# Start-up phase of the hybrid layer kernel: load queues and instruction order while x and the first weight block are split into high and low parts

A Trainium2 kernel in Tile, reviewed for correctness before it was run.

## The reference

~~~python
import math
import jax, jax.numpy as jnp
from jax import lax
import numpy as np
D_MODEL = 1024
BATCH = 1
SEQ = 512
DEPTH = 1
D_MIX = D_MODEL
HEAD_DIM = 64
D_POOL = D_MIX // 4
D_CONV = D_MIX // 4
D_NSA = D_MIX // 2
N_POOL_GROUPS = 4
POOL_GROUP = D_POOL // N_POOL_GROUPS
POOL_WINDOWS = (2, 4, 8, 16)
CONV_WIDTH = 3
N_HEADS = D_NSA // HEAD_DIM
N_KV = 2
GROUP = N_HEADS // N_KV
D_KV = N_KV * HEAD_DIM
CMP_BLOCK = 32
CMP_STRIDE = 16
CMP_HIDDEN = 128
SLC_BLOCK = 64
N_SELECT = 16
N_LOCAL = 2
WINDOW = 512
Q_BLOCK = 128
N_BUCKETS = 32
MAX_DISTANCE = 128
ALPHA = (2 * DEPTH) ** 0.25
BETA = (8 * DEPTH) ** -0.25
LN_EPS = 1e-5
NEG = -1e30
FORCED = 1e9
PROJ_SIZES = (D_POOL, D_POOL,
              D_CONV, D_CONV, D_CONV, D_CONV,
              D_NSA, D_KV, D_KV, D_KV, D_KV, D_KV, D_KV, 3 * N_HEADS, D_NSA)
D_PROJ = sum(PROJ_SIZES)
kernel_name = 'hymba_pool_conv_nsa_deepnorm'
def layer_norm(x, g, b):
    xf = x.astype(jnp.float32)
    mu = jnp.mean(xf, axis=-1, keepdims=True)
    var = jnp.mean(jnp.square(xf - mu), axis=-1, keepdims=True)
    return ((xf - mu) * lax.rsqrt(var + LN_EPS) * g + b).astype(x.dtype)
def rel_bucket(dist):
    n = jnp.maximum(dist, 0)
    max_exact = N_BUCKETS // 2
    nf = jnp.maximum(n, 1).astype(jnp.float32)
    large = max_exact + (jnp.log(nf / max_exact) / math.log(MAX_DISTANCE / max_exact)
                         * (N_BUCKETS - max_exact)).astype(jnp.int32)
    large = jnp.minimum(large, N_BUCKETS - 1)
    return jnp.where(n < max_exact, n, large)
def pool_mixer(v, w_grp, scale):
    B_, T, _ = v.shape
    vf = v.astype(jnp.float32)
    cs = jnp.pad(jnp.cumsum(vf, axis=1), ((0, 0), (1, 0), (0, 0)))
    pos = jnp.arange(T)
    outs = []
    for gi, w in enumerate(POOL_WINDOWS):
        sl = slice(gi * POOL_GROUP, (gi + 1) * POOL_GROUP)
        start = jnp.maximum(pos + 1 - w, 0)
        cnt = (pos + 1 - start).astype(jnp.float32)[None, :, None]
        outs.append((cs[:, 1:, sl] - cs[:, start, sl]) / cnt - vf[..., sl])
    p = jnp.stack(outs, axis=2)
    y = jnp.einsum('btgc,gcd->btgd', p, w_grp).reshape(B_, T, D_POOL)
    return (y * scale).astype(v.dtype)
def short_conv_mixer(b, c, xin, conv_w):
    u = c * xin
    T = u.shape[1]
    up = jnp.pad(u, ((0, 0), (CONV_WIDTH - 1, 0), (0, 0)))
    y = sum(conv_w[k] * up[:, k:k + T] for k in range(CONV_WIDTH))
    return b * y
def compress(kv, pe, w1, w2):
    B_, T = kv.shape[:2]
    n_cmp = (T - CMP_BLOCK) // CMP_STRIDE + 1
    idx = jnp.arange(n_cmp)[:, None] * CMP_STRIDE + jnp.arange(CMP_BLOCK)[None, :]
    blk = kv[:, idx] + pe[None, None, :, None, :]
    blk = jnp.moveaxis(blk, 3, 2).reshape(B_, n_cmp, N_KV, CMP_BLOCK * HEAD_DIM)
    out = jax.nn.silu(blk @ w1) @ w2
    return out.transpose(0, 2, 1, 3)
def nsa_mixer(q, k_cmp, v_cmp, k_slc, v_slc, k_win, v_win, gates,
              pe_k, w1_k, w2_k, pe_v, w1_v, w2_v, rel_bias):
    B_, T = q.shape[:2]
    f32 = jnp.float32
    n_cmp = (T - CMP_BLOCK) // CMP_STRIDE + 1
    n_slc = T // SLC_BLOCK
    n_qb = T // Q_BLOCK
    k_sel = min(N_SELECT, n_slc)
    heads = lambda a: a.reshape(B_, T, N_KV, HEAD_DIM)
    kc = compress(heads(k_cmp), pe_k, w1_k, w2_k).astype(f32)
    vc = compress(heads(v_cmp), pe_v, w1_v, w2_v).astype(f32)
    ksb = heads(k_slc).transpose(0, 2, 1, 3).reshape(B_, N_KV, n_slc, SLC_BLOCK, HEAD_DIM)
    vsb = heads(v_slc).transpose(0, 2, 1, 3).reshape(B_, N_KV, n_slc, SLC_BLOCK, HEAD_DIM)
    pad = ((0, 0), (0, 0), (WINDOW, 0), (0, 0))
    kwp = jnp.pad(heads(k_win).transpose(0, 2, 1, 3), pad)
    vwp = jnp.pad(heads(v_win).transpose(0, 2, 1, 3), pad)
    qbl = q.reshape(B_, n_qb, Q_BLOCK, N_KV, GROUP, HEAD_DIM).transpose(1, 0, 3, 4, 2, 5)
    gbl = gates.reshape(B_, n_qb, Q_BLOCK, N_KV, GROUP, 3).transpose(1, 0, 3, 4, 2, 5)
    rel_gr = rel_bias.T.reshape(N_KV, GROUP, N_BUCKETS).astype(f32)
    cstart = np.arange(n_cmp)[:, None] * CMP_STRIDE
    sstart = np.arange(n_slc)[None, :] * SLC_BLOCK
    overlap = np.clip(np.minimum(cstart + CMP_BLOCK, sstart + SLC_BLOCK) - np.maximum(cstart, sstart), 0, None)
    ov = jnp.asarray(overlap / CMP_STRIDE, dtype=f32)
    cmp_end = jnp.arange(n_cmp) * CMP_STRIDE + CMP_BLOCK - 1
    slc_idx = jnp.arange(n_slc)
    bi = jnp.arange(B_)[:, None, None, None]
    gi = jnp.arange(N_KV)[None, :, None, None]
    g5 = jnp.arange(N_KV)[None, :, None, None, None]
    r5 = jnp.arange(GROUP)[None, None, :, None, None]
    scale = HEAD_DIM ** -0.5
    def masked_softmax(s, m):
        return jnp.where(m, jax.nn.softmax(jnp.where(m, s, NEG), axis=-1), 0.0)
    def block(args):
        qb, gb, qi = args
        t = qi * Q_BLOCK + jnp.arange(Q_BLOCK)
        qf = qb.astype(f32) * scale
        d1 = t[:, None] - cmp_end[None, :]
        m1 = d1 >= 0
        s1 = jnp.einsum('bgrqd,bgnd->bgrqn', qf, kc) + rel_gr[:, :, rel_bucket(d1)]
        p1 = masked_softmax(s1, m1)
        o1 = jnp.einsum('bgrqn,bgnd->bgrqd', p1, vc)
        imp = jnp.einsum('bgrqn,nj->bgqj', p1, ov)
        back = (t // SLC_BLOCK)[:, None] - slc_idx[None, :]
        forced = (slc_idx[None, :] == 0) | ((back >= 0) & (back < N_LOCAL))
        score = jnp.where(forced, FORCED, jnp.where(back >= 0, imp, NEG))
        _, sel = lax.top_k(score, k_sel)
        kg = ksb[bi, gi, sel].reshape(B_, N_KV, Q_BLOCK, k_sel * SLC_BLOCK, HEAD_DIM).astype(f32)
        vg = vsb[bi, gi, sel].reshape(B_, N_KV, Q_BLOCK, k_sel * SLC_BLOCK, HEAD_DIM).astype(f32)
        kpos = (sel[..., None] * SLC_BLOCK + jnp.arange(SLC_BLOCK)).reshape(B_, N_KV, Q_BLOCK, -1)
        d2 = t[None, None, :, None] - kpos
        m2 = (d2 >= 0)[:, :, None]
        s2 = jnp.einsum('bgrqd,bgqkd->bgrqk', qf, kg) + rel_gr[g5, r5, rel_bucket(d2)[:, :, None]]
        o2 = jnp.einsum('bgrqk,bgqkd->bgrqd', masked_softmax(s2, m2), vg)
        start = qi * Q_BLOCK
        kw = lax.dynamic_slice_in_dim(kwp, start, Q_BLOCK + WINDOW, axis=2).astype(f32)
        vw = lax.dynamic_slice_in_dim(vwp, start, Q_BLOCK + WINDOW, axis=2).astype(f32)
        kpos3 = start - WINDOW + jnp.arange(Q_BLOCK + WINDOW)
        d3 = t[:, None] - kpos3[None, :]
        m3 = (d3 >= 0) & (d3 < WINDOW) & (kpos3[None, :] >= 0)
        s3 = jnp.einsum('bgrqd,bgkd->bgrqk', qf, kw) + rel_gr[:, :, rel_bucket(d3)]
        o3 = jnp.einsum('bgrqk,bgkd->bgrqd', masked_softmax(s3, m3), vw)
        g = jax.nn.sigmoid(gb.astype(f32))
        return g[..., 0:1] * o1 + g[..., 1:2] * o2 + g[..., 2:3] * o3
    out = lax.map(block, (qbl, gbl, jnp.arange(n_qb)))
    return out.transpose(1, 0, 4, 2, 3, 5).reshape(B_, T, D_NSA).astype(q.dtype)
def hybrid_layer(x, w_in, w_out, pool_w, pool_scale, conv_w,
                 pe_k, w1_k, w2_k, pe_v, w1_v, w2_v, rel_bias, ln_g, ln_b):
    proj = x @ w_in
    split_points = np.cumsum(PROJ_SIZES)[:-1].tolist()
    (pool_v, pool_z, conv_b, conv_c, conv_x, conv_z,
     q, k_cmp, v_cmp, k_slc, v_slc, k_win, v_win, gates, nsa_z) = jnp.split(proj, split_points, axis=-1)
    y_pool = jax.nn.silu(pool_z) * pool_mixer(pool_v, pool_w, pool_scale)
    y_conv = jax.nn.silu(conv_z) * short_conv_mixer(conv_b, conv_c, conv_x, conv_w)
    y_nsa = jax.nn.silu(nsa_z) * nsa_mixer(q, k_cmp, v_cmp, k_slc, v_slc, k_win, v_win, gates,
                                           pe_k, w1_k, w2_k, pe_v, w1_v, w2_v, rel_bias)
    y = jnp.concatenate([y_pool, y_conv, y_nsa], axis=-1) @ w_out
    return layer_norm(ALPHA * x + y, ln_g, ln_b)
def setup_inputs(seed: int = 0) -> dict:
    key = jax.random.key(seed)
    ks = jax.random.split(key, 16)
    f = jnp.float32
    nrm = lambda k, s: jax.random.normal(k, s, f)
    return {
        'x': nrm(ks[0], (BATCH, SEQ, D_MODEL)),
        'w_in': nrm(ks[1], (DEPTH, D_MODEL, D_PROJ)) * D_MODEL ** -0.5,
        'w_out': nrm(ks[2], (DEPTH, D_MIX, D_MODEL)) * (D_MIX ** -0.5 * BETA),
        'pool_w': nrm(ks[3], (DEPTH, N_POOL_GROUPS, POOL_GROUP, POOL_GROUP)) * POOL_GROUP ** -0.5,
        'pool_scale': 1.0 + 0.1 * nrm(ks[4], (DEPTH, D_POOL)),
        'conv_w': nrm(ks[5], (DEPTH, CONV_WIDTH, D_CONV)) * CONV_WIDTH ** -0.5,
        'cmp_pe_k': 0.1 * nrm(ks[6], (DEPTH, CMP_BLOCK, HEAD_DIM)),
        'cmp_w1_k': nrm(ks[7], (DEPTH, CMP_BLOCK * HEAD_DIM, CMP_HIDDEN)) * (CMP_BLOCK * HEAD_DIM) ** -0.5,
        'cmp_w2_k': nrm(ks[8], (DEPTH, CMP_HIDDEN, HEAD_DIM)) * (2.0 * CMP_HIDDEN ** -0.5),
        'cmp_pe_v': 0.1 * nrm(ks[9], (DEPTH, CMP_BLOCK, HEAD_DIM)),
        'cmp_w1_v': nrm(ks[10], (DEPTH, CMP_BLOCK * HEAD_DIM, CMP_HIDDEN)) * (CMP_BLOCK * HEAD_DIM) ** -0.5,
        'cmp_w2_v': nrm(ks[11], (DEPTH, CMP_HIDDEN, HEAD_DIM)) * (2.0 * CMP_HIDDEN ** -0.5),
        'rel_bias': 0.5 * nrm(ks[12], (N_BUCKETS, N_HEADS)),
        'ln_g': 1.0 + 0.02 * nrm(ks[13], (DEPTH, D_MODEL)),
        'ln_b': 0.02 * nrm(ks[14], (DEPTH, D_MODEL)),
    }
def reference(x, w_in, w_out, pool_w, pool_scale, conv_w, cmp_pe_k, cmp_w1_k, cmp_w2_k,
              cmp_pe_v, cmp_w1_v, cmp_w2_v, rel_bias, ln_g, ln_b):
    h = x
    for l in range(DEPTH):
        h = hybrid_layer(h, w_in[l], w_out[l], pool_w[l], pool_scale[l], conv_w[l],
                         cmp_pe_k[l], cmp_w1_k[l], cmp_w2_k[l],
                         cmp_pe_v[l], cmp_w1_v[l], cmp_w2_v[l],
                         rel_bias, ln_g[l], ln_b[l])
    return h
_drawn_inputs = setup_inputs
def setup_inputs(seed=0):
    import zlib
    import numpy as np
    out = dict(_drawn_inputs(seed))
    spreads = {}
    factors = {'pool_scale': 4.648,
     'cmp_pe_k': 25.372,
     'cmp_pe_v': 5.549,
     'rel_bias': 3.026,
     'ln_g': 7.517,
     'ln_b': 7.879}
    for name, (base, spread) in spreads.items():
        noise = np.random.default_rng([zlib.crc32(name.encode()), seed]).standard_normal(out[name].shape)
        drawn = base * np.exp(spread * noise) if base else spread * noise
        out[name] = __import__('jax').numpy.asarray(drawn.astype(out[name].dtype))
    for name, factor in factors.items():
        out[name] = (out[name] * factor).astype(out[name].dtype)
    return out
~~~

## The kernel before

This version passed the check below.

~~~python
import math
from contextlib import ExitStack
import numpy as np
import concourse.bass as bass
import concourse.tile as tile
from concourse import mybir
from concourse._compat import with_exitstack
F32 = mybir.dt.float32
F32R = mybir.dt.float32r
AF = mybir.ActivationFunctionType
OP = mybir.AluOpType
AX = mybir.AxisListType
PSUM = bass.MemoryType.PSUM
ALPHA = 2.0 ** 0.25
LN_EPS = 1e-5
NEG = -1e30
BIG = 3e38
WARM = 15
DIST_K = 4
ORDER = 'fffffffsfsfffffffsfsfffvsfsffsvffsfvffcfsfvfcfsffsvfffecsvsevvffsvffevcffssfvffscfvsefsfvcfsfvssffvffvefvfsvsfvefvcffffvffcfffevffvfoveoooooooo'
LN_PAT = 'pv'
LN_POOL = 2
AHEAD = {
    'c': '959039',
    'f': '63997809',
    'k': '61554252',
    'm': '422940779267862324995530',
    'q': '73',
    'r': '46830106',
    's': '705090893159799105913050',
    't': '079316606000883497144749',
    'v': '396009660527979198065988',
    'w': '478590311999175296954993011621992699669846900530399981144869701769995935',
    'x': '29223482',
    'y': '0675',
    'z': '68090106',
}
MIXERS = 'pm0 pz1 n2 pm1 po0 n3 cc0 po1 cx0 cz0 cb0 cc1 cx1 cz1 cb1'
ENG = {
    'g': 'vvvpvvpppvvppppvpvppppvp',
    't': 'ppvppvvppvppppppvpvvpvvvvpvvvpvpppvvpvppvppv',
    'w': 'ppvvpvpvpvvppvppvpvvvpvpvppvvvppvvvvvvppvvvvvpvpppvvvpvvvpvvvvpvvpvv',
    'y': 'vpvppvpv',
    'z': 'vvvppvvp',
}
PRI_END = 60
END_CUT = 768
OH_PAT = 'v'
CMP_PAT = 'av'
NB = {'pj': 2, 'S': 4, 'O': 2}
BUFS = {'raw': 4, 'hl': 4, 'P': 2, 'X': 2, 'Y': 2, 'pt': 2, 'tmp': 4, 'pct': 2}
M_PAT = 'p'
PRI_LN = 10
VB_TAGS = ('S', 'S', 'O', 'O')
QB_ORDER = (3, 1, 0, 2)
def dram(ap, offset, dims):
    return bass.AP(tensor=ap.tensor, offset=ap.offset + offset, ap=dims)
@with_exitstack
def hybrid_layer(ctx, tc, xT, xres, wk4, wv, wc, wo, w1k, w1v, small, poolw, relb, onehot, lng, lnb,
                 scr0, scr1, scrp, scrc, out):
    nc = tc.nc
    pe, act, dve, pool = nc.tensor, nc.scalar, nc.vector, nc.gpsimd
    cp = ctx.enter_context(tc.tile_pool(name="const", bufs=1))
    wk = ctx.enter_context(tc.tile_pool(name="work", bufs=1))
    ps = ctx.enter_context(tc.tile_pool(name="psum", bufs=1, space=PSUM))
    def bank(tag, name="bk"):
        return ps.tile([128, 512], F32, name=name, tag=tag, bufs=NB[tag])
    def tmp(name, n=528):
        return wk.tile([128, n], F32, name=name, tag="tmp", bufs=BUFS["tmp"])
    def mm(*args, **kw):
        return tc.keep_in_program_order(pe.matmul(*args, **kw))
    cnt = {}
    eng = {"a": act, "v": dve, "p": pool}
    def cast(eng, dst, src):
        if eng is act:
            act.activation(dst, src, AF.Copy)
        elif eng is pool:
            pool.tensor_scalar(dst, src, 1.0, 0.0, op0=OP.mult, op1=OP.add)
        else:
            dve.tensor_copy(dst, src)
    def rest(eng, dst, src, h):
        eng.tensor_tensor(dst, src, h.bitcast(F32), op=OP.subtract)
    def load(src, n, q=nc.sync):
        raw = wk.tile([128, 512], F32, name="raw", tag="raw", bufs=BUFS["raw"])
        return raw[:, :n], q.dma_start(raw[:, :n], src)
    def parts(raw, h, l, on=dve):
        cast(act, h, raw)
        rest(on, l, raw, h)
    def ahead(kind):
        i = cnt["+" + kind] = cnt.get("+" + kind, -1) + 1
        return tc.high_priority(offset=20 * int(AHEAD[kind][i]))
    def turn_of(kind):
        i = cnt[kind] = cnt.get(kind, -1) + 1
        return eng[ENG[kind][i]]
    def weights(src, n):
        with ahead("w"):
            raw, ins = load(src, n)
            cnt["dma"] = ins
            hl = wk.tile([128, 2, 512], F32R, name="hl", tag="hl", bufs=BUFS["hl"])
            parts(raw, hl[:, 0, :n], hl[:, 1, :n], turn_of("w"))
        return hl
    def x_tile(name):
        return wk.tile([128, 512], F32R, name=name, tag="x", bufs=16)
    small_t = cp.tile([128, 202], F32)
    SC_POOL, SC_INVC, SC_CONV, SC_PEK, SC_PEV, SC_W2K, SC_W2V = 0, 4, 36, 42, 58, 74, 138
    rbn = cp.tile([33, 8], F32)
    sel = cp.tile([128, 64], F32)
    T = cp.tile([128, 8, 512], F32)
    rb31 = cp.tile([128, 8], F32)
    xh, xl = [], []
    warm = nc.const_aps.tensor(1.0, [128, 256], mybir.dt.bfloat16)
    wb = bank("O", "warm")
    for _ in range(WARM):
        mm(wb[:, :256], warm[:, :128], warm, start=True, stop=True)
    act.activation(tmp("tbl", 1), warm[:, :1], AF.Tanh)
    def three(o, wh, wl, k, start, stop):
        mm(o, wh, xh[k], start=start, stop=False)
        mm(o, wh, xl[k], start=False, stop=False)
        mm(o, wl, xh[k], start=False, stop=stop)
    oh_t = tmp("oh")[:33, :384]
    ohr = wk.tile([128, 512], F32R, name="ohr", tag="pth", bufs=BUFS["pt"])[:33, :384]
    def small_loads():
        pool.memset(rbn[32:33], NEG)
        nc.sync.dma_start(oh_t, onehot)
        nc.sync.dma_start(rbn[0:32], relb)
        nc.sync.dma_start(rb31, dram(relb, 31 * 8, [[0, 128], [1, 8]]))
        nc.sync.dma_start(small_t, small)
    def distances():
        bv = bank("O", "bv")
        rbh, rbl = (wk.tile([33, 8], F32R, name="rbs", tag="rbs", bufs=2) for _ in range(2))
        cast(eng[OH_PAT], ohr, oh_t)
        cast(pool, rbh, rbn)
        rest(pool, rbl, rbn, rbh)
        mm(bv[:8, :384], rbh, ohr, start=True, stop=False)
        mm(bv[:8, :384], rbl, ohr, start=False, stop=True)
        bvs = tmp("bvs")[:8, :384]
        act.activation(bvs, bv[:8, :384], AF.Copy)
        nc.sync.dma_start(scr0, bvs)
        nc.sync.dma_start(dram(scr1, 0, [[3072, 32], [1, 3072]]), dram(scr0, 0, [[0, 32], [1, 3072]]))
        for g in range(2):
            for j in range(4):
                nc.sync.dma_start(T[32 * j:32 * j + 32, 4 * g:4 * g + 4, 256:512],
                                  dram(scr1, 127 - 32 * j + 1536 * g, [[3071, 32], [384, 4], [1, 256]]))
    KB = [bank(t) for t in ("S", "S", "pj", "pj")]
    khl = {}
    def big(name):
        return wk.tile([128, 1024], F32, name=name, tag=name, bufs=BUFS[name])
    xin = [big(t) for t in ("X", "X", "Y", "Y")]
    win = [big("P"), big("P")]
    xraw = [xin[k // 2][:, 512 * (k % 2):512 * (k % 2) + 512] for k in range(8)]
    kraw = [win[k // 2][:, 512 * (k % 2):512 * (k % 2) + 512] for k in range(4)]
    kraw += [wk.tile([128, 512], F32, name="raw", tag="raw", bufs=BUFS["raw"]) for _ in range(4)]
    def two(t, src, k):
        nc.sync.dma_start(t.rearrange("p (k n) -> p k n", k=2), src[k:k + 2].rearrange("k p n -> p k n"))
    nc.sync.dma_start(xraw[0], xT[0])
    nc.sync.dma_start(kraw[0][:, :128], wk4[0, :, :128])
    nc.sync.dma_start(kraw[0][:, 128:512], wk4[0, :, 128:])
    nc.sync.dma_start(xraw[1], xT[1])
    nc.sync.dma_start(kraw[1], wk4[1])
    two(xin[1], xT, 2)
    two(win[1], wk4, 2)
    small_loads()
    two(xin[2], xT, 4)
    nc.sync.dma_start(kraw[4], wk4[4])
    nc.sync.dma_start(kraw[5], wk4[5])
    two(xin[3], xT, 6)
    nc.sync.dma_start(kraw[6], wk4[6])
    nc.sync.dma_start(kraw[7], wk4[7])
    for k in range(8):
        xh.append(x_tile(f"xh{k}"))
        xl.append(x_tile(f"xl{k}"))
        khl[k] = hl = wk.tile([128, 2, 512], F32R, name="hl", tag="hl", bufs=BUFS["hl"])
        raw = kraw[k]
        if k == 0:
            cast(dve, xh[0], xraw[0])
            cast(pool, hl[:, 0, :128], raw[:, :128])
            cast(act, hl[:, 0, 128:512], raw[:, 128:512])
            rest(dve, xl[0], xraw[0], xh[0])
            rest(pool, hl[:, 1, :128], raw[:, :128], hl[:, 0, :128])
            rest(dve, hl[:, 1, 128:512], raw[:, 128:512], hl[:, 0, 128:512])
        else:
            parts(xraw[k], xh[k], xl[k])
            parts(raw, hl[:, 0], hl[:, 1])
        if k < 6:
            for c in range(4):
                three(KB[c], khl[k][:, 0, c * 128:(c + 1) * 128], khl[k][:, 1, c * 128:(c + 1) * 128],
                      k, k == 0, False)
        if k == DIST_K:
            distances()
        if k == 2:
            ident = tmp("ident", 128)
            pool.memset(ident, 0.0)
            pool.affine_select(out=ident, in_=ident, compare_op=OP.not_equal, fill=1.0, base=0,
                               pattern=[[-1, 128]], channel_multiplier=1)
            dve.tensor_copy(sel[0:64], ident[0:64, 0:64])
            dve.tensor_copy(sel[64:128], ident[64:128, 64:128])
            act.activation(T[:, :, 0:256], rb31[:, :, None].to_broadcast([128, 8, 256]), AF.Copy)
    for c in (2, 0, 1, 3):
        for k in (6, 7):
            three(KB[c], khl[k][:, 0, c * 128:(c + 1) * 128], khl[k][:, 1, c * 128:(c + 1) * 128], k, False, k == 7)
    qs = cp.tile([128, 8, 512], F32R)
    def queries(c, p):
        for s in range(2):
            a, b = slice(64 * s, 64 * s + 64), slice(64 - 64 * s, 128 - 64 * s)
            h = 2 * c + s
            act.activation(qs[a, h], p[a], AF.Copy, scale=0.125)
            dve.scalar_tensor_tensor(qs[b, h], p[a], 0.125, qs[a, h].bitcast(F32), op0=OP.mult, op1=OP.subtract)
    KS = [cp.tile([128, 2, 2, 512], F32R, name=f"KS{g}") for g in range(2)]
    def keys(br, g):
        p = KB[br]
        a, b = slice(64 * g, 64 * g + 64), slice(64 - 64 * g, 128 - 64 * g)
        act.activation(KS[g][a, 0, br], p[a], AF.Copy)
        rest(dve, KS[g][a, 1, br], p[a], KS[g][a, 0, br])
        cast(pool, KS[g][b, 0, br], KS[g][a, 0, br].bitcast(F32))
        cast(pool, KS[g][b, 1, br], KS[g][a, 1, br].bitcast(F32))
    queries(0, KB[2])
    keys(0, 0)
    keys(1, 0)
    queries(1, KB[3])
    keys(0, 1)
    keys(1, 1)
    def scores(qb, g, c, brs):
        w = (qb + 1) * 128
        nb = len(brs)
        qc = slice(qb * 128, qb * 128 + 128)
        st = wk.tile([128, 2, 2, 2], F32, name="st", tag="st", bufs=6)
        P = big("P")[:, :2 * nb * w].rearrange("p (h b w) -> p h b w", h=2, b=nb)
        for j in range(2):
            h = 4 * g + 2 * c + j
            p = bank("S", "s")[:, :nb * w].rearrange("p (b w) -> p b w", b=nb)
            for part in range(2):
                mm(p, qs[:, h, qc], KS[g][:, part, brs[0]:brs[0] + nb, :w], start=part == 0, stop=part == 1)
            for b in range(nb):
                dve.tensor_tensor_reduce(out=P[:, j, b], in0=p[:, b], in1=T[:, h, 512 - w:], scale=-1.0,
                                         scalar=BIG, op0=OP.add, op1=OP.min, accum_out=st[:, 0, j, b:b + 1])
                act.activation(P[:, j, b], P[:, j, b], AF.Exp, bias=st[:, 0, j, b:b + 1], scale=-1.0,
                               accum_out=st[:, 1, j, b:b + 1])
        return P, st
    subs = []
    for g in range(2):
        for qb in QB_ORDER:
            for c in range(2):
                subs += [(qb, g, c, (0,)), (qb, g, c, (1,))] if qb >= 2 else [(qb, g, c, (0, 1))]
    have_gates = []
    VS = cp.tile([128, 4, 4, 128], F32R)
    G = cp.tile([128, 4, 24], F32)
    def values_gates():
        VB = [bank(t) for t in VB_TAGS]
        for k in range(8):
            hl = weights(wv[k], 280)
            if k:
                yield
            wh, wl = hl[:, 0, :280], hl[:, 1, :280]
            for tb in range(4):
                o = VB[tb][:, :280]
                ts = slice(tb * 128, tb * 128 + 128)
                mm(o, xh[k][:, ts], wh, start=k == 0, stop=False)
                mm(o, xh[k][:, ts], wl, start=False, stop=False)
                mm(o, xl[k][:, ts], wh, start=False, stop=k == 7)
        for tb in range(4):
            p = VB[tb]
            pv = p[:, :256].rearrange("p (b d) -> p b d", b=4)
            act.activation(VS[:, tb, :, 0:64], pv, AF.Copy)
            rest(dve, VS[:, tb, :, 64:128], pv, VS[:, tb, :, 0:64])
            act.activation(G[:, tb], p[:, 256:280], AF.Tanh, scale=0.5)
        dve.tensor_scalar(G, G, 1.0, 0.25, op0=OP.add, op1=OP.mult)
        dve.memset(G[0:31, 0, 0::3], 0.0)
        have_gates.append(True)
    def chunk(i):
        p = bank("pj")
        for half in range(2):
            hl = weights(wc[i, half], 512)
            if half:
                yield
            for j in range(4):
                k = half * 4 + j
                three(p, hl[:, 0, j * 128:j * 128 + 128], hl[:, 1, j * 128:j * 128 + 128], k, k == 0, k == 7)
        return p
    def y_tile(name):
        return wk.tile([128, 4, 512], F32R, name=name, tag="y", bufs=4)
    yh_n, yl_n = y_tile("yhn"), y_tile("yln")
    KC = cp.tile([128, 2, 2, 32], F32R)
    VC = cp.tile([128, 2, 128], F32R)
    def blocks(i, pe_col):
        XS = y_tile("xs").rearrange("p a b -> p (a b)").rearrange("p (c t s) -> p c t s", c=16, t=2)
        pec = small_t[:, pe_col:pe_col + 16]
        act.activation(XS[:, :, 0, 31], pec, AF.Copy)
        rest(dve, XS[:, :, 1, 31], pec, XS[:, :, 0, 31])
        dve.memset(XS[:, :, :, 63].bitcast(F32), 0.0)
        p = yield from chunk(2 + i)
        for g in range(2):
            for par in range(2):
                src = p[64 * g:64 * g + 64]
                src = bass.AP(tensor=src.tensor, offset=src.offset + par, ap=[src.ap[0], [2, 16], [16, 31]])
                d = slice(64 * par, 64 * par + 64)
                with ahead("x"):
                    act.activation(XS[d, :, 0, g * 32:g * 32 + 31], src, AF.Copy)
                    rest(dve, XS[d, :, 1, g * 32:g * 32 + 31], src, XS[d, :, 0, g * 32:g * 32 + 31])
        return XS
    def compress(i, w1, w2_col):
        x = XS[i]
        hp = bank("S", "hp")
        for q4 in range(4):
            hl = weights(w1[q4], 512)
            if q4:
                yield
            for j in range(4):
                c = q4 * 4 + j
                mm(hp[:, :256], x[:, c], hl[:, :, j * 128:j * 128 + 128], start=c == 0, stop=c == 15)
        with ahead("c"):
            hs = tmp("hs", 256)
            act.activation(hs, hp[:, :256], AF.Copy)
        yield
        with ahead("c"):
            hq = bank("S", "hq")
            mm(hq[:, :64], hs[:, 0:128], sel, start=True, stop=False)
            mm(hq[:, :64], hs[:, 128:256], sel, start=False, stop=True)
            hb = wk.tile([128, 1], F32, name="hb", tag="hb", bufs=2)
            dve.tensor_scalar(hb, hq[:, 31:32], 0.5, None, op0=OP.mult)
            th = wk.tile([128, 64], F32, name="th", tag="hid", bufs=3)
            act.activation(th, hq[:, :64], AF.Tanh, bias=hb, scale=0.5)
            hid = wk.tile([128, 64], F32, name="hid", tag="hid", bufs=3)
            dve.tensor_scalar(hid, hq[:, :64], 0.5, hb, op0=OP.mult, op1=OP.add)
            dve.scalar_tensor_tensor(hid, th, 1.0, hid, op0=OP.add, op1=OP.mult)
            w2 = small_t[:, w2_col:w2_col + 64]
        yield
        with ahead("c"):
            o = bank("S", "cmpo")
            if i == 0:
                w22 = tmp("w22", 128)
                pool.tensor_copy(w22.rearrange("p (a b) -> p a b", a=2), w2[:, None, :].to_broadcast([128, 2, 64]))
                mm(o[:, :64], w22, hid, start=True, stop=True)
                ov = o[:, :64].rearrange("p (g n) -> p g n", g=2)
                act.activation(KC[:, :, 0], ov, AF.Copy)
                rest(dve, KC[:, :, 1], ov, KC[:, :, 0])
            else:
                for g in range(2):
                    h4 = tmp("h4", 128)
                    pool.tensor_copy(h4.rearrange("p (a b) -> p a b", a=4),
                                     hid[:, None, g * 32:g * 32 + 32].to_broadcast([128, 4, 32]))
                    mm(o[:, g * 64:g * 64 + 64], h4, w2, start=True, stop=True)
                ov = o[:, :128].rearrange("p (g d) -> p g d", g=2)
                act.activation(VC[:, :, 0:64], ov, AF.Copy)
                rest(dve, VC[:, :, 64:128], ov, VC[:, :, 0:64])
    def gate_of(z, p):
        with ahead("z"):
            act.activation(z, p, AF.Tanh, scale=0.5)
            dve.scalar_tensor_tensor(z, z, 1.0, p, op0=OP.add, op1=OP.mult)
        return z
    zn = {}
    OB = {}
    PCT = [cp.tile([128, 512], F32R, name=f"pct{i}") for i in range(BUFS["pct"])]
    for t in PCT:
        pool.memset(t[64:128].bitcast(F32), 0.0)
    pcts = [0, 0]
    def cmp_scores(qb, g):
        qc = slice(qb * 128, qb * 128 + 128)
        p = bank("S", "sc")[:, :256].rearrange("p (h t n) -> p h t n", h=4, t=2)
        for j in range(4):
            mm(p[:, j], qs[:, 4 * g + j, qc], KC[:, g], start=True, stop=True)
        pc = wk.tile([128, 4, 32], F32, name="pc", tag="pc", bufs=2)
        n = 7 + 8 * qb
        c0 = 31 + 16 * (24 - 8 * qb)
        pool.memset(pc, 0.0)
        pn = pc[:, :, :n]
        dve.tensor_tensor(pn, p[:, :, 0, :n], T[:, 4 * g:4 * g + 4, c0:512:16], op=OP.add)
        dve.tensor_tensor(pn, p[:, :, 1, :n], pn, op=OP.add)
        m = wk.tile([128, 2, 4], F32, name="cm", tag="cm", bufs=2)
        dve.tensor_reduce(m[:, 0], pn, axis=AX.X, op=OP.max)
        dve.tensor_tensor(pn, pn, m[:, 0, :, None].to_broadcast([128, 4, n]), op=OP.subtract)
        act.activation(pn, pn, AF.Exp)
        dve.tensor_reduce(m[:, 1], pn, axis=AX.X, op=OP.add)
        dve.reciprocal(m[:, 1], m[:, 1])
        dve.tensor_tensor(m[:, 1], m[:, 1], G[:, qb, 12 * g:12 * g + 12:3], op=OP.mult)
        pool.tensor_tensor(pn, pn, m[:, 1, :, None].to_broadcast([128, 4, n]), op=OP.mult)
        hl = wk.tile([128, 2, 4, 32], F32R, name="pchl", tag="pchl", bufs=1)
        cast(eng[CMP_PAT[0]], hl[:, 0], pc)
        rest(eng[CMP_PAT[1]], hl[:, 1], pc, hl[:, 0])
        X = wk.tile([128, 2, 128], F32, name="pcx", tag="pcx", bufs=1)
        dve.transpose(X, hl.rearrange("p t h n -> p t (h n)").bitcast(F32))
        th = PCT[pcts[0] % len(PCT)]
        pcts[0] += 1
        d = 128 * 256 * (4 * g + qb)
        nc.sync.dma_start(dram(scrc, d, [[256, 128], [1, 256]]), X.rearrange("p t f -> p (t f)"))
        for t in range(2):
            nc.sync.dma_start(th[32 * t:32 * t + 32].bitcast(F32).rearrange("p (i f) -> p i f", i=4),
                              dram(scrc, d + 128 * t, [[256, 32], [32 * 256, 4], [1, 128]]))
        return th
    def scale(qb, g, c, brs, P, st):
        nb = len(brs)
        sv = st[:, 1, :, :nb]
        dve.reciprocal(sv, sv)
        gv = G[:, qb, 12 * g + 6 * c:12 * g + 6 * c + 6].rearrange("p (j r) -> p j r", r=3)
        turn_of("g").tensor_tensor(sv, sv, gv[:, :, 1 + brs[0]:1 + brs[0] + nb], op=OP.mult)
        for j in range(2):
            for b in range(nb):
                act.activation(P[:, j, b], P[:, j, b], AF.Copy, scale=st[:, 1, j, b:b + 1])
    def turn(n, P):
        nk = P.shape[2] * P.shape[3] // 128
        run = nk * 64
        X = big("X")[:, :4 * run].rearrange("p (j k h s) -> p j k h s", j=4, k=nk, h=2)
        Y = big("Y")[:, :4 * run].rearrange("p (i f) -> p i f", i=4)
        for h in range(2):
            dve.transpose(X[:, :, :, h].rearrange("p j k s -> p k j s"),
                          P[:, h].rearrange("p b (k j s) -> p (b k) j s", j=4, s=32))
        d = 128 * 1024 * n
        nc.sync.dma_start(dram(scrp, d, [[4 * run, 128], [1, 4 * run]]), X.rearrange("p j k h s -> p (j k h s)"))
        for j in range(4):
            nc.sync.dma_start(Y[32 * j:32 * j + 32],
                              dram(scrp, d + j * run, [[4 * run, 32], [128 * run, 4], [1, run]]))
        return Y
    def values(qb, g, c, brs, Y):
        first = (qb, g) not in OB
        if first:
            OB[qb, g] = bank("O", "o")
        O = OB[qb, g][:, 256 * c:256 * c + 256]
        nk = len(brs) * (qb + 1)
        work = []
        for k0 in range(0, nk, 2):
            n = min(2, nk - k0)
            th = wk.tile([128, 512], F32R, name="pth", tag="pth", bufs=BUFS["pt"])
            tl = wk.tile([128, 512], F32R, name="ptl", tag="ptl", bufs=BUFS["pt"])
            th, tl = (t[:, :256 * n].rearrange("p (i f) -> p i f", i=4) for t in (th, tl))
            t = Y[:, :, k0 * 64:k0 * 64 + n * 64]
            cast(act, th, t)
            rest(turn_of("t"), tl, t, th)
            work += [(k0 + k, th[:, :, 64 * k:64 * k + 64], tl[:, :, 64 * k:64 * k + 64]) for k in range(n)]
        for part in (1, 2):
            for w in work:
                v = VS[:, w[0] % (qb + 1), 2 * brs[w[0] // (qb + 1)] + g]
                mm(O, v, w[part], start=first, stop=False, skip_group_check=True)
                first = False
    def finish(qb, g, th):
        qc = slice(qb * 128, qb * 128 + 128)
        O = OB[qb, g]
        mm(O, VC[:, g], th.rearrange("p (i c f) -> p c i f", i=4, c=2), start=False, stop=True,
                  skip_group_check=True)
        Ov = O.rearrange("p (m s q) -> p s m q", m=8, s=2)
        y = wk.tile([128, 2, 128], F32, name="yo", tag="yo", bufs=2)
        with ahead("f"):
            for s in range(2):
                a, b = slice(64 * s, 64 * s + 64), slice(64 - 64 * s, 128 - 64 * s)
                ya = y[a].rearrange("p c (i q) -> p (c i) q", i=4)
                act.activation(ya, Ov[b, s], AF.Copy)
                dve.tensor_tensor(ya, Ov[a, s], ya, op=OP.add)
        turn_of("y").tensor_tensor(y, y, zn[g][:, :, qc], op=OP.mult)
        cast(act, yh_n[:, 2 * g:2 * g + 2, qc], y)
        rest(turn_of("z"), yl_n[:, 2 * g:2 * g + 2, qc], y, yh_n[:, 2 * g:2 * g + 2, qc])
    bdh = cp.tile([128, 2, 128], F32R)
    bdl = cp.tile([128, 2, 128], F32R)
    half_c = cp.tile([128, 8], F32)
    def setup_mixers():
        bd = tmp("bd", 256).rearrange("p (c m) -> p c m", c=2)
        pool.memset(bd, 0.0)
        for c in range(2):
            for s in range(2):
                nc.scalar.dma_start(bd[64 * s:64 * s + 64, c, 64 * s:64 * s + 64], poolw[2 * c + s])
        cast(pool, bdh, bd)
        rest(pool, bdl, bd, bdh)
        dve.tensor_scalar(half_c[:, 0:2], small_t[:, SC_POOL:SC_POOL + 2], 0.5, None, op0=OP.mult)
        dve.tensor_scalar(half_c[:, 2:8], small_t[:, SC_CONV:SC_CONV + 6], 0.5, None, op0=OP.mult)
    ypc = {}
    def y_parts():
        if not ypc:
            ypc["h"], ypc["l"] = y_tile("yhp"), y_tile("ylp")
    def put_y(k, y):
        y_parts()
        with ahead("y"):
            act.activation(ypc["h"][:, k], y, AF.Copy)
            rest(dve, ypc["l"][:, k], y, ypc["h"][:, k])
    mix_z = {}
    mix_d = {}
    def mix_gate(c, base):
        p = yield from chunk(base)
        mix_z[c] = gate_of(tmp("zp", 512), p)
    def pool_mix(c, base):
        p = yield from chunk(base)
        v, a, b = tmp("pv"), tmp("pa"), tmp("pb")
        for t in (v, a, b):
            pool.memset(t[:, :16], 0.0)
        act.activation(v[:, 16:], p, AF.Copy)
        def step(o, i, sh, rows=slice(0, 128)):
            eng[M_PAT].tensor_tensor(o[rows, 16:], i[rows, 16:], i[rows, 16 - sh:528 - sh], op=OP.add)
        step(a, v, 1)
        if c == 0:
            step(b, a, 2, slice(64, 128))
        else:
            step(b, a, 2)
            step(a, b, 4)
            step(b, a, 8, slice(64, 128))
        inv = small_t[:, SC_INVC + 16 * c:SC_INVC + 16 * c + 16]
        for s, t in ((0, a), (1, b)):
            r = slice(64 * s, 64 * s + 64)
            wdw = (2, 4, 8, 16)[2 * c + s]
            e = wk.tile([128, 16], F32, name="edge", tag="edge", bufs=2)
            pool.tensor_tensor(e[r], t[r, 16:32], inv[r], op=OP.mult)
            pool.tensor_tensor(e[r], e[r], v[r, 16:32], op=OP.subtract)
            dve.scalar_tensor_tensor(v[r, 16:], t[r, 16:], 1.0 / wdw, v[r, 16:], op0=OP.mult, op1=OP.subtract)
            pool.tensor_copy(v[r, 16:32], e[r])
        y_parts()
        dh, dl = ypc["h"][:, c], ypc["l"][:, c]
        act.activation(dh, v[:, 16:], AF.Copy)
        rest(dve, dl, v[:, 16:], dh)
        mix_d[c] = dh, dl
    def pool_out(c):
        dh, dl = mix_d[c]
        z = mix_z[c]
        o = bank("S")
        mm(o, bdh[:, c], dh, start=True, stop=False)
        mm(o, bdh[:, c], dl, start=False, stop=False)
        mm(o, bdl[:, c], dh, start=False, stop=True)
        dve.scalar_tensor_tensor(z, o, half_c[:, c:c + 1], z, op0=OP.mult, op1=OP.mult)
        put_y(c, z)
    conv_t = {}
    def conv_c(c, base):
        p = yield from chunk(base)
        conv_t[c] = ct, u = tmp("cc"), tmp("cu")
        dve.memset(u[:, :2], 0.0)
        act.activation(ct[:, :512], p, AF.Copy)
    def conv_x(c, base):
        p = yield from chunk(base)
        ct, u = conv_t[c]
        dve.tensor_tensor(u[:, 2:514], p, ct[:, :512], op=OP.mult)
        t = ct[:, :512]
        w = half_c[:, 2 + 3 * c:5 + 3 * c]
        act.activation(t, u[:, 2:514], AF.Copy, scale=w[:, 2:3])
        dve.scalar_tensor_tensor(t, u[:, 1:513], w[:, 1:2], t, op0=OP.mult, op1=OP.add)
        dve.scalar_tensor_tensor(t, u[:, 0:512], w[:, 0:1], t, op0=OP.mult, op1=OP.add)
    def conv_z(c, base):
        p = yield from chunk(base)
        z = mix_z[2 + c] = gate_of(tmp("zp", 512), p)
        pool.tensor_tensor(z, z, conv_t[c][0][:, :512], op=OP.mult)
    def conv_b(c, base):
        p = yield from chunk(base)
        z = mix_z[2 + c]
        dve.tensor_tensor(z, p, z, op=OP.mult)
        put_y(2 + c, z)
    mhalf = cp.tile([128, 1], F32)
    pool.memset(mhalf, -0.5)
    R, WO = {}, {}
    def wo_parts(half, k):
        if (half, k) in WO:
            return WO[half, k]
        if k in (4, 5):
            with ahead("w"):
                raw, _ = load(wo[k, half], 512)
                hl = x_tile("woh"), x_tile("wol")
                parts(raw, *hl)
        else:
            t = weights(wo[k, half], 512)
            hl = t[:, 0], t[:, 1]
        WO[half, k] = hl
        return hl
    def proj(o, tb, half, ks, cs=slice(0, 512)):
        ts = slice(tb * 128, tb * 128 + 128)
        for k in ks:
            yh, yl = (ypc["h"], ypc["l"]) if k < 4 else (yh_n, yl_n)
            wh, wl = (t[:, cs] for t in wo_parts(half, k))
            mm(o, yh[:, k % 4, ts], wh, start=k == ks[0], stop=False)
            mm(o, yh[:, k % 4, ts], wl, start=False, stop=False)
            mm(o, yl[:, k % 4, ts], wh, start=False, stop=k == ks[-1])
    def first_part(half, tb):
        if not R:
            for t in range(4):
                for h in range(2):
                    R[t, h] = wk.tile([128, 512], F32, name="r", tag="x", bufs=16)
                    nc.sync.dma_start(R[t, h], xres[t, :, h])
        o = bank("pj")
        proj(o, tb, half, range(4))
        r = R[tb, half]
        with ahead("r"):
            dve.scalar_tensor_tensor(r, r, ALPHA, o, op0=OP.mult, op1=OP.add)
    GB = []
    late = []
    def second_part(tb, final):
        if not GB:
            g2 = wk.tile([128, 2, 512], F32, name="lng", tag="zn", bufs=2)
            for half in range(2):
                GB.append(g2[:, half])
            for half in range(2):
                GB.append(tmp("lnb", 512))
            for i, t in enumerate(GB):
                nc.sync.dma_start(t, dram(lng if i < 2 else lnb, 512 * (i % 2), [[0, 128], [1, 512]]))
        m = wk.tile([128, 12], F32, name="ln", tag="ln", bufs=2)
        cuts = ((0, 0, 512), (1, 0, END_CUT - 512), (1, END_CUT - 512, 512)) if final else ((0, 0, 512), (1, 0, 512))
        n = len(cuts)
        for i, (half, a, b) in enumerate(cuts):
            o = bank("pj" if i < 2 else "S")[:, a:b]
            if i:
                yield
            proj(o, tb, half, range(4, 8), slice(a, b))
            x = R[tb, half][:, a:b]
            with tc.high_priority(offset=PRI_END if final else PRI_LN):
                dve.scalar_tensor_tensor(x, x, 1.0, o, op0=OP.mult, op1=OP.add, accum_out=m[:, i:i + 1])
                if i == 0:
                    first = dve.tensor_scalar(m[:, 6:7], m[:, 0:1], -1.0 / 512 / 32, None, op0=OP.mult)
                act.activation(o, x, AF.Square, bias=m[:, 6:7], scale=1.0 / 32, accum_out=m[:, 3 + i:4 + i])
                if i == n - 2:
                    for c in range(1, n - 1):
                        dve.tensor_tensor(m[:, 0:1], m[:, 0:1], m[:, c:c + 1], op=OP.add)
                        dve.tensor_tensor(m[:, 3:4], m[:, 3:4], m[:, 3 + c:4 + c], op=OP.add)
                    dve.tensor_scalar(m[:, 3:4], m[:, 3:4], LN_EPS, None, op0=OP.add)
            while late:
                with tc.issue_after(first.ins):
                    late.pop()()
        with tc.high_priority(offset=PRI_END if final else PRI_LN):
            early = dve.tensor_scalar(m[:, 7:8], m[:, 0:1], m[:, n - 1:n], -1.0 / 1024,
                                      op0=OP.add, op1=OP.mult).ins
            dve.scalar_tensor_tensor(m[:, 8:9], m[:, 6:7], -32.0, m[:, 7:8], op0=OP.mult, op1=OP.add)
            dve.scalar_tensor_tensor(m[:, 9:10], m[:, 8:9], m[:, 8:9], m[:, 3:4],
                                     op0=OP.mult, op1=OP.subtract)
            ready = dve.tensor_tensor(m[:, 10:11], m[:, n + 2:n + 3], m[:, 9:10], op=OP.subtract)
            pool.tensor_tensor(m[:, 11:12], m[:, 10:11], mhalf, op=OP.pow)
        def norm():
            on_pool = [] if tb in QB_ORDER[LN_POOL:] else [i for i in range(2) if LN_PAT[i] == "p"]
            for i, (half, a, b) in enumerate(cuts):
                x = R[tb, half][:, a:b]
                with tc.issue_after(early if final and i == 1 else ready.ins):
                    if i in on_pool:
                        pool.tensor_scalar(x, x, m[:, 7:8], m[:, 11:12], op0=OP.add, op1=OP.mult)
                        pool.tensor_tensor(x, x, GB[half], op=OP.mult)
                    else:
                        dve.scalar_tensor_tensor(x, x, m[:, 7:8], GB[half][:, a:b], op0=OP.add, op1=OP.mult)
            for i, (half, a, b) in enumerate(cuts):
                x = R[tb, half][:, a:b]
                if i in on_pool:
                    pool.tensor_tensor(x, x, GB[2 + half], op=OP.add)
                else:
                    dve.scalar_tensor_tensor(x, x, m[:, 11:12], GB[2 + half][:, a:b], op0=OP.mult, op1=OP.add)
                (nc.scalar if final and i == 0 else nc.sync).dma_start(out[tb, :, half, a:b], x)
        if tb == QB_ORDER[-2]:
            late.append(norm)
        else:
            norm()
    setup_mixers()
    def nz(c):
        if c % 2 == 0:
            zn[c // 2] = wk.tile([128, 2, 512], F32, name="zn", tag="zn", bufs=2)
        p = yield from chunk(4 + c)
        gate_of(zn[c // 2][:, c % 2], p)
    XS = {}
    def kv_cmp(i):
        XS[i] = yield from blocks(i, (SC_PEK, SC_PEV)[i])
    def q_chunk(c):
        p = yield from chunk(c - 2)
        with ahead("q"):
            queries(c, p)
    def pieces(fs):
        for f in fs:
            r = f()
            if r is None:
                yield
                continue
            yield from r
            if r.__name__ != "weave":
                yield
    def weave(a, b, turns):
        both = {"a": a(), "b": b()}
        for t in turns:
            next(both[t], None)
            yield
        assert next(both["a"], None) is None and next(both["b"], None) is None
    mixers = {
        "pm0": lambda: pool_mix(0, 9), "po0": lambda: pool_out(0), "pz1": lambda: mix_gate(1, 10),
        "pm1": lambda: pool_mix(1, 11), "po1": lambda: pool_out(1), "n2": lambda: nz(2), "n3": lambda: nz(3),
        "cc0": lambda: conv_c(0, 12), "cx0": lambda: conv_x(0, 13), "cz0": lambda: conv_z(0, 14),
        "cb0": lambda: conv_b(0, 15), "cc1": lambda: conv_c(1, 16), "cx1": lambda: conv_x(1, 17),
        "cz1": lambda: conv_z(1, 18), "cb1": lambda: conv_b(1, 19),
    }
    fill = pieces([
        values_gates, lambda: kv_cmp(0), lambda: nz(0), lambda: kv_cmp(1),
        lambda: weave(lambda: compress(0, w1k, SC_W2K), lambda: pieces([lambda: nz(1), lambda: q_chunk(2)]), "aaaabbabba"),
        lambda: weave(lambda: compress(1, w1v, SC_W2V), lambda: pieces([lambda: q_chunk(3), lambda: mix_gate(0, 8)]),
                      "aaaabbabba"),
    ] + [mixers[name] for name in MIXERS.split()] + [
        lambda half=half, tb=tb: first_part(half, tb) for half in range(2) for tb in QB_ORDER])
    def attend():
        for n, u in enumerate(subs):
            with ahead("s"):
                scored.append((n, u, *scores(*u)))
            yield
    def weigh():
        while scored:
            n, u, P, st = scored.pop(0)
            with ahead("m"):
                scale(*u, P, st)
            with ahead("t"):
                turned.append((u, turn(n, P)))
    def gather():
        while True:
            (qb, g, c, brs), Y = turned.pop(0)
            with ahead("v"):
                values(qb, g, c, brs, Y)
            yield
    groups = [(qb, g) for g in range(2) for qb in QB_ORDER]
    scored, turned = [], []
    pcs = {}
    def compressed():
        for qb, g in groups:
            assert pcts[0] - pcts[1] < len(PCT)
            with ahead("k"):
                pcs[qb, g] = cmp_scores(qb, g)
            yield
    def finishes():
        for qb, g in groups:
            finish(qb, g, pcs[qb, g])
            pcts[1] += 1
            yield
    ends = pieces([lambda tb=tb: second_part(tb, tb == QB_ORDER[-1]) for tb in QB_ORDER])
    steps = {"s": attend(), "v": gather(), "c": compressed(), "e": finishes(), "f": fill, "o": ends}
    for letter in ORDER.replace(" ", ""):
        next(steps[letter])
        if have_gates:
            weigh()
    assert next(fill, None) is None and next(ends, None) is None
def rel_bucket(dist):
    n = np.maximum(dist, 0)
    nf = np.maximum(n, 1).astype(np.float32)
    large = 16 + (np.log(nf / np.float32(16)) / np.float32(math.log(8.0)) * np.float32(16)).astype(np.int32)
    return np.where(n < 16, n, np.minimum(large, 31))
def shape_constants():
    oh = np.zeros((33, 384), np.float32)
    for w in range(384):
        d = 255 - w
        oh[rel_bucket(np.array(d)) if d >= 0 else 32, w] = 1.0
    inv = np.zeros((128, 2, 16), np.float32)
    for c in range(2):
        for s in range(2):
            wdw = (2, 4, 8, 16)[2 * c + s]
            inv[64 * s:64 * s + 64, c] = (1.0 / np.minimum(np.arange(1, 17), wdw)).astype(np.float32)
    return oh, inv.reshape(128, 32)
def kernel(**inputs):
    import concourse.bacc as bacc
    from concourse.bass_utils import run_bass_kernel_spmd
    a = {k: np.asarray(v) for k, v in inputs.items()}
    x, w_in, w_out = a["x"][0], a["w_in"][0], a["w_out"][0]
    oh, inv = shape_constants()
    at = np.cumsum([0, 256, 256, 256, 256, 256, 256, 512, 128, 128, 128, 128, 128, 128, 24, 512])
    names = ("pv", "pz", "cb", "cc", "cx", "cz", "q", "kc", "vc", "ks", "vs", "kw", "vw", "g", "nz")
    col = {n: w_in[:, at[i]:at[i + 1]] for i, n in enumerate(names)}
    def chunks(n):
        return [col[n][:, i:i + 128] for i in range(0, col[n].shape[1], 128)]
    xT = x.T.reshape(8, 128, 512)
    wk4 = np.concatenate([col["ks"], col["kw"], col["q"][:, :256]], 1).reshape(8, 128, 512)
    wv = np.concatenate([col["vs"], col["vw"], col["g"]], 1).reshape(8, 128, 280)
    pz, pv, cb, cc, cx, cz = (chunks(n) for n in ("pz", "pv", "cb", "cc", "cx", "cz"))
    wc = chunks("q")[2:] + chunks("kc") + chunks("vc") + chunks("nz")
    for c in range(2):
        wc += [pz[c], pv[c]]
    for c in range(2):
        wc += [cc[c], cx[c], cz[c], cb[c]]
    wc = np.stack(wc).reshape(20, 2, 4, 128, 128).transpose(0, 1, 3, 2, 4).reshape(20, 2, 128, 512)
    wo = w_out.reshape(8, 128, 2, 512).transpose(0, 2, 1, 3)
    def w1(m):
        return m.reshape(4, 4, 128, 128).transpose(0, 2, 1, 3).reshape(4, 128, 512)
    def pe_cols(m):
        return m.reshape(16, 128).T
    small = np.concatenate([
        a["pool_scale"][0].reshape(2, 128).T, np.zeros((128, 2), np.float32), inv,
        a["conv_w"][0].reshape(3, 2, 128).transpose(2, 1, 0).reshape(128, 6),
        pe_cols(a["cmp_pe_k"][0]), pe_cols(a["cmp_pe_v"][0]), a["cmp_w2_k"][0], a["cmp_w2_v"][0]], 1)
    arrays = {
        "xT": xT, "xres": x.reshape(4, 128, 2, 512), "wk4": wk4, "wv": wv, "wc": wc, "wo": wo,
        "w1k": w1(a["cmp_w1_k"][0]), "w1v": w1(a["cmp_w1_v"][0]), "small": small, "poolw": a["pool_w"][0],
        "relb": a["rel_bias"], "onehot": oh, "lng": a["ln_g"][0], "lnb": a["ln_b"][0],
    }
    arrays = {k: np.ascontiguousarray(v) for k, v in arrays.items()}
    nc = bacc.Bacc("TRN2", target_bir_lowering=False, num_devices=1)
    args = [nc.dram_tensor(k, v.shape, mybir.dt.from_np(v.dtype), kind="ExternalInput").ap()
            for k, v in arrays.items()]
    args.append(nc.dram_tensor("scr0", (8, 384), F32, kind="Internal").ap())
    args.append(nc.dram_tensor("scr1", (128, 8, 384), F32, kind="Internal").ap())
    args.append(nc.dram_tensor("scrp", (24, 128, 1024), F32, kind="Internal").ap())
    args.append(nc.dram_tensor("scrc", (8, 128, 256), F32, kind="Internal").ap())
    args.append(nc.dram_tensor("out", (1, 512, 1024), F32, kind="ExternalOutput").ap())
    args[-1] = args[-1].rearrange("b (t p) (h f) -> (b t) p h f", p=128, f=512)
    with tile.TileContext(nc, schedule_with_timeline_sim=True) as tc:
        hybrid_layer(tc, *args)
    r = run_bass_kernel_spmd(nc, [arrays], core_ids=[0])
    return r.results[0]["out"]
~~~

## The change

The change shortens the start of the kernel, where x and the first projection weights are loaded, split into high and low parts and multiplied. It issues the first two x slices, the one-hot table and the relative-bias rows from the ScalarE DMA queue, so that they no longer share the sync queue with the weight loads. It pins the start-up casts and subtractions on ScalarE and VectorE to program order with `tc.keep_in_program_order`, so that less urgent work cannot slip ahead of the next k slice. The identity setup and the `T` fill move one trip later, and the NEG row of `rbn` is written up front.

~~~diff
--- before.py
+++ after.py
@@ -72,15 +72,15 @@
     cnt = {}
     eng = {"a": act, "v": dve, "p": pool}
     def cast(eng, dst, src):
         if eng is act:
-            act.activation(dst, src, AF.Copy)
+            return act.activation(dst, src, AF.Copy)
         elif eng is pool:
-            pool.tensor_scalar(dst, src, 1.0, 0.0, op0=OP.mult, op1=OP.add)
+            return pool.tensor_scalar(dst, src, 1.0, 0.0, op0=OP.mult, op1=OP.add)
         else:
-            dve.tensor_copy(dst, src)
+            return dve.tensor_copy(dst, src)
     def rest(eng, dst, src, h):
-        eng.tensor_tensor(dst, src, h.bitcast(F32), op=OP.subtract)
+        return eng.tensor_tensor(dst, src, h.bitcast(F32), op=OP.subtract)
     def load(src, n, q=nc.sync):
         raw = wk.tile([128, 512], F32, name="raw", tag="raw", bufs=BUFS["raw"])
         return raw[:, :n], q.dma_start(raw[:, :n], src)
     def parts(raw, h, l, on=dve):
@@ -107,29 +107,27 @@
     sel = cp.tile([128, 64], F32)
     T = cp.tile([128, 8, 512], F32)
     rb31 = cp.tile([128, 8], F32)
     xh, xl = [], []
+    kept = tc.keep_in_program_order
     warm = nc.const_aps.tensor(1.0, [128, 256], mybir.dt.bfloat16)
     wb = bank("O", "warm")
     for _ in range(WARM):
         mm(wb[:, :256], warm[:, :128], warm, start=True, stop=True)
-    act.activation(tmp("tbl", 1), warm[:, :1], AF.Tanh)
     def three(o, wh, wl, k, start, stop):
         mm(o, wh, xh[k], start=start, stop=False)
         mm(o, wh, xl[k], start=False, stop=False)
         mm(o, wl, xh[k], start=False, stop=stop)
     oh_t = tmp("oh")[:33, :384]
     ohr = wk.tile([128, 512], F32R, name="ohr", tag="pth", bufs=BUFS["pt"])[:33, :384]
+    pool.memset(rbn[32:33], NEG)
     def small_loads():
-        pool.memset(rbn[32:33], NEG)
-        nc.sync.dma_start(oh_t, onehot)
-        nc.sync.dma_start(rbn[0:32], relb)
         nc.sync.dma_start(rb31, dram(relb, 31 * 8, [[0, 128], [1, 8]]))
         nc.sync.dma_start(small_t, small)
     def distances():
         bv = bank("O", "bv")
         rbh, rbl = (wk.tile([33, 8], F32R, name="rbs", tag="rbs", bufs=2) for _ in range(2))
-        cast(eng[OH_PAT], ohr, oh_t)
+        kept(cast(eng[OH_PAT], ohr, oh_t))
         cast(pool, rbh, rbn)
         rest(pool, rbl, rbn, rbh)
         mm(bv[:8, :384], rbh, ohr, start=True, stop=False)
         mm(bv[:8, :384], rbl, ohr, start=False, stop=True)
@@ -151,12 +149,15 @@
     kraw = [win[k // 2][:, 512 * (k % 2):512 * (k % 2) + 512] for k in range(4)]
     kraw += [wk.tile([128, 512], F32, name="raw", tag="raw", bufs=BUFS["raw"]) for _ in range(4)]
     def two(t, src, k):
         nc.sync.dma_start(t.rearrange("p (k n) -> p k n", k=2), src[k:k + 2].rearrange("k p n -> p k n"))
-    nc.sync.dma_start(xraw[0], xT[0])
+    nc.scalar.dma_start(xraw[0], xT[0])
     nc.sync.dma_start(kraw[0][:, :128], wk4[0, :, :128])
     nc.sync.dma_start(kraw[0][:, 128:512], wk4[0, :, 128:])
-    nc.sync.dma_start(xraw[1], xT[1])
+    nc.scalar.dma_start(xraw[1], xT[1])
+    act.activation(tmp("tbl", 1), warm[:, :1], AF.Tanh)
+    nc.scalar.dma_start(oh_t, onehot)
+    nc.scalar.dma_start(rbn[0:32], relb)
     nc.sync.dma_start(kraw[1], wk4[1])
     two(xin[1], xT, 2)
     two(win[1], wk4, 2)
     small_loads()
@@ -173,29 +174,30 @@
         raw = kraw[k]
         if k == 0:
             cast(dve, xh[0], xraw[0])
             cast(pool, hl[:, 0, :128], raw[:, :128])
-            cast(act, hl[:, 0, 128:512], raw[:, 128:512])
-            rest(dve, xl[0], xraw[0], xh[0])
+            kept(cast(act, hl[:, 0, 128:512], raw[:, 128:512]))
+            kept(rest(dve, xl[0], xraw[0], xh[0]))
             rest(pool, hl[:, 1, :128], raw[:, :128], hl[:, 0, :128])
-            rest(dve, hl[:, 1, 128:512], raw[:, 128:512], hl[:, 0, 128:512])
+            kept(rest(dve, hl[:, 1, 128:512], raw[:, 128:512], hl[:, 0, 128:512]))
         else:
-            parts(xraw[k], xh[k], xl[k])
-            parts(raw, hl[:, 0], hl[:, 1])
+            for t, h, l in ((xraw[k], xh[k], xl[k]), (raw, hl[:, 0], hl[:, 1])):
+                kept(cast(act, h, t))
+                kept(rest(dve, l, t, h))
         if k < 6:
             for c in range(4):
                 three(KB[c], khl[k][:, 0, c * 128:(c + 1) * 128], khl[k][:, 1, c * 128:(c + 1) * 128],
                       k, k == 0, False)
         if k == DIST_K:
             distances()
-        if k == 2:
+        if k == 3:
             ident = tmp("ident", 128)
             pool.memset(ident, 0.0)
             pool.affine_select(out=ident, in_=ident, compare_op=OP.not_equal, fill=1.0, base=0,
                                pattern=[[-1, 128]], channel_multiplier=1)
-            dve.tensor_copy(sel[0:64], ident[0:64, 0:64])
-            dve.tensor_copy(sel[64:128], ident[64:128, 64:128])
-            act.activation(T[:, :, 0:256], rb31[:, :, None].to_broadcast([128, 8, 256]), AF.Copy)
+            kept(dve.tensor_copy(sel[0:64], ident[0:64, 0:64]))
+            kept(dve.tensor_copy(sel[64:128], ident[64:128, 64:128]))
+            kept(act.activation(T[:, :, 0:256], rb31[:, :, None].to_broadcast([128, 8, 256]), AF.Copy))
     for c in (2, 0, 1, 3):
         for k in (6, 7):
             three(KB[c], khl[k][:, 0, c * 128:(c + 1) * 128], khl[k][:, 1, c * 128:(c + 1) * 128], k, False, k == 7)
     qs = cp.tile([128, 8, 512], F32R)
@@ -456,10 +458,10 @@
             for s in range(2):
                 nc.scalar.dma_start(bd[64 * s:64 * s + 64, c, 64 * s:64 * s + 64], poolw[2 * c + s])
         cast(pool, bdh, bd)
         rest(pool, bdl, bd, bdh)
-        dve.tensor_scalar(half_c[:, 0:2], small_t[:, SC_POOL:SC_POOL + 2], 0.5, None, op0=OP.mult)
-        dve.tensor_scalar(half_c[:, 2:8], small_t[:, SC_CONV:SC_CONV + 6], 0.5, None, op0=OP.mult)
+        kept(dve.tensor_scalar(half_c[:, 0:2], small_t[:, SC_POOL:SC_POOL + 2], 0.5, None, op0=OP.mult))
+        kept(dve.tensor_scalar(half_c[:, 2:8], small_t[:, SC_CONV:SC_CONV + 6], 0.5, None, op0=OP.mult))
     ypc = {}
     def y_parts():
         if not ypc:
             ypc["h"], ypc["l"] = y_tile("yhp"), y_tile("ylp")
~~~

## The check

The check is the build for the chip, then a run in the instruction-level simulator with its race detector on. The run must end, and the outputs must be finite and agree with the reference within bounds. The ways it can end:

A. it passes
B. a data race: two accesses to the same memory (SBUF, PSUM or DRAM) that nothing orders, a PSUM bank conflict among them
C. a semaphore race: a wait that different increments can meet, or an increment or clear that is not ordered with a wait and can change what the wait sees
D. deadlock or hang: instructions wait on each other for ever, whether the build finds the cycle, the simulator stops, or the run times out
E. NaN or inf turns up in an output or on the way
F. wrong values: finite, but they differ from the reference by more than the check allows
G. a read of memory that was never written or still holds another tile's data, or an access out of bounds
H. the build refuses the kernel: no space, an operand or instruction that the hardware rules do not allow, or a check of the builder such as low-precision accumulation
I. the chip stops the program with an error

## The review, before the run

The arithmetic is untouched. The change affects which queue issues four loads, where a few instructions stand, and extra ordering edges. The main risk is a scheduling cycle between the new order and the slot waits, followed by a lost dependency on a moved load.

**Ordering edges against slots.** Every kept edge points forward in program order, per engine or as one chain. A cycle therefore needs a slot wait that points backward: a first write needing a tile whose last access comes later in the code.
- `hl` has 4 slots and eight `khl` tiles. `khl[4]` needs `khl[0]`, last read by the k=0 `three` calls. `khl[6]` and `khl[7]` need `khl[2]` and `khl[3]`, read at k=2 and k=3. All these reads come earlier. Only `khl[6]` and `khl[7]` remain live for the closing `(2, 0, 1, 3)` loop.
- `tmp` has 4 slots, first written in the order tbl, oh, ident, bvs, as before. `tmp("oh")` is called before `tmp("tbl", 1)`, but the slot comes at the first write, and the Tanh still precedes the `oh_t` load. The fifth tile, `bd`, comes when all four are finished in code order.
- `raw` holds `kraw[4..7]` in exactly 4 slots, and the next user is `weights` in `values_gates`. X, Y and P each hold two start-up tiles, read by k=7 at the latest.
- `pth` (ohr), `rbs` (two tiles, two slots) and `x` (16 of 16) fit without reuse. Bank tag O holds warm and bv in 2 slots.

**The chains by engine.** ScalarE runs the hl[0] cast, the k=1..3 casts, the `T` fill (needs `rb31`), then k=4, the `bvs` copy (needs the `bv` matmuls) and k=5..7. VectorE runs the subtractions to k=3, the two `sel` copies (need ident from GpSimd), k=4, the `ohr` cast (needs `oh_t`), k=5..7, then `half_c` (needs `small_t`). No outside producer depends on a later kept instruction. The `bv` matmuls follow k=4 on TensorE and need only `ohr` and the GpSimd split of `rbn`. `half_c` ends the VectorE chain, ahead of any `issue_after` edge in the layer norm.

**Moved loads.** `nc.scalar.dma_start(xraw[0], xT[0])` and the `xraw[1]` load fill disjoint halves of `xin[0]`, and their readers depend on those tile writes. The Trainium skill's "DMA: Bandwidth & Descriptors" says that queue order does not order completion. Nothing here relies on it, because Tile puts a semaphore wait on each consumer. The ScalarE queue is already used for `poolw` and one output store.

**`rbn`.** GpSimd writes row 32 and the DMA writes rows 0–31. `cast(pool, rbh, rbn)` reads all 33 rows after both. `small_loads` still fills `rb31` and `small_t`, so no producer was lost.

**`sel` and `T`.** The ident block runs at k == 3 instead of 2. `sel` is first read in `compress` and `T` in `scores`, both far later. `distances` fills the other columns, 256:512.

**PSUM.** Accumulation flags, bank tags and matmul order are unchanged. Tile still guards the banks.

**Python.** `cast` and `rest` now return the instruction on every branch, so `kept` never receives None. The loop names `t, h, l` are new or rebound locals of `hybrid_layer`, and no nested function reads them free. `kept` is bound before its first use and before `setup_mixers()` runs. `turn_of` and `ahead` are consumed in the same order, so the engine and priority strings still match.

**Numerics.** The replaced `parts` calls become the same ScalarE cast and VectorE subtract, with the same operands and dtypes.

The place that deserves the least trust is `kept` on ScalarE and VectorE, since the old code used that call only for matmuls. A changed schedule might also expose a tight slot later on. The forward-edge argument closes the slot question for the code touched here.

Chances: A 0.90, B 0.02, C 0.01, D 0.03, E 0.005, F 0.01, G 0.01, H 0.01, I 0.005.

Forecast: A

## The result

The version passed the check. It also gave the right result on a Trainium2 chip.

## Which parts matter

Each of these was run through the same check:

- the change without its part at lines 122 to 131 (from `def small_loads():`) of the kernel before: passed the check
- the change without its part at lines 155 to 158 (from `nc.sync.dma_start(xraw[0], xT[0])`) of the kernel before: was refused by the build ("  line 776, in kernel: with tile.TileContext(nc, schedule_with_timeline_sim=True) as tc:")

## Why

The change passes because every read it touches still has a writer earlier in the code, and every new ordering edge points the same way as the data and the slots.

**The moved loads.** `oh_t` and `rbn[0:32]` left `small_loads` and came back as `nc.scalar.dma_start(oh_t, onehot)` and `nc.scalar.dma_start(rbn[0:32], relb)`. Both stand before `distances()`, which reads them through `kept(cast(eng[OH_PAT], ohr, oh_t))` and `cast(pool, rbh, rbn)`. Tile derives each wait from the tile's accesses, so the change of queue does not change what the readers wait for.

The second left-out run decides how much hangs on this pair of edits. Without the part that starts at `nc.sync.dma_start(xraw[0], xT[0])`, the loads of `oh_t` and `rbn[0:32]`, and with them the `tbl` Tanh, whose result nothing reads, are gone from one place and not added at the other. The build then refused the kernel. In that version `oh_t` has no writer at all, and rows 0 to 31 of `rbn` have none either. The printed text names only the `with tile.TileContext` line, so which missing write stopped the build is inferred. `oh_t` is the likelier: a tile gets its slot at its first write, and `rbn` still has the memset of row 32.

The first left-out run tests the opposite slip. With the `small_loads` part taken out, both loads are issued twice, once from each queue, the memset returns to `small_loads`, and the `ohr` cast loses its `kept`. It passed. A second write of the same bytes before the reader is thus ordered, and that version did not need that one `kept` to pass.

**Slots of `tmp`.** First writes come as tbl, oh, ident, bvs, in four slots. The identity block moves to `if k == 3:`, still before `distances()` at `DIST_K = 4`, so the order is unchanged. The next user is `bd` in `setup_mixers`, after all four have had their last access in code order.

**Slots of `hl` under the pinned casts.** Eight `khl` tiles share four slots. `khl[4]` to `khl[7]` take over from `khl[0]` to `khl[3]`, whose matmuls stand in trips k=0 to k=3. The pinned casts and the pinned matmuls therefore agree in direction.

One slot would break this (not run). The waiter would be the first write of `khl[7]`, in trip k=7. The holder would be `khl[6]`, whose last read stands later, in the closing loop over `(2, 0, 1, 3)`. There the c=0 read of `khl[6]` is pinned behind the c=2 read of `khl[7]`, so neither could go first.

**Pinned VectorE and ScalarE work.** The `sel` copies need `ident` from GpSimd, the `T` fill needs `rb31`, and the `half_c` operations need `small_t`. Each producer is issued earlier and depends on no later pinned instruction.

**`rbn`.** GpSimd writes row 32 and the DMA writes rows 0 to 31, so the two do not overlap. Dropping the memset while moving it would leave row 32 unwritten under `cast(pool, rbh, rbn)` (not run).

**Numbers.** The loop that replaces `parts` issues the same ScalarE copy and VectorE subtraction on the same operands. `cast` and `rest` return their instruction on every branch, so `kept` gets one each time.

The evidence does not settle whether `keep_in_program_order` keeps one chain per engine or one for all, nor whether the other `kept` calls matter. No run leaves those out. Whether the change saves time is not shown either.

## On a chip

A simulator pass leaves open how DMA completions fall in time on hardware: the Trainium skill's "DMA: Bandwidth & Descriptors" says that two DMAs on one queue may finish their writes in either order and that only the full semaphore count means the data has landed. Here a run on a Trainium2 chip gave the right result; how many runs that covers is not shown.

## The review in hindsight

The forecast was right. Two steps decided it. The first is the slot count, "A cycle therefore needs a slot wait that points backward", worked through for `hl`, `tmp`, `raw` and the rest. The second is the check of writers under `rbn`, ending in "so no producer was lost".

The left-out runs support that second step: the kernel is refused when the new loads are missing, and passes when they are issued twice.

There is one real weakness. The review was right to keep "`kept` on ScalarE and VectorE" in doubt, and the version with all of these calls passed; the run without the `kept` of the `ohr` cast does not test that doubt. The only shown failure comes from the removed and re-added loads. The line that concludes no producer was lost names `rbn`, `rb31` and `small_t`. It does not name `oh_t`, whose new load appears only in passing in the `tmp` count. Matching each removed `dma_start` with its replacement would have put the emphasis there.

## What to carry to other kernels

When loads move between queues or helpers, pair each removed `dma_start` with the one that replaces it and with its first reader: here the kernel was refused when the removed loads had no replacement, and passed when they were issued twice. When instructions are pinned to program order, check that each slot a pinned write needs is freed by reads earlier in that order. Rely on the wait at the consumer and not on the queue for the order of DMA writes, as the Trainium skill's "DMA: Bandwidth & Descriptors" requires.
